# A change to a kernel

A Trainium2 kernel in Tile. Each change is traced through the code before it is run; then its result is given, and at the end why.

## The inputs

From the reference program:

~~~python
D_MODEL = 1024
BATCH = 1
SEQ = 1024
DEPTH = 1
CHUNK = 64
D_MIX = D_MODEL
D_A = D_MIX // 2
D_B = D_MIX - D_A
A_HEADS = 4
A_HEAD_DIM = D_A // A_HEADS
SGU_BLOCK = 128
B_HEADS = 4
B_V_DIM = D_B // B_HEADS
B_QK_DIM = B_V_DIM // 2
D_QK = B_HEADS * B_QK_DIM
QK_CONV = 4
D_FF = 2816
FFN_CONV = 3
LN_EPS = 1e-5
DEEPNORM_ALPHA = (2 * DEPTH) ** 0.25
DEEPNORM_BETA = (8 * DEPTH) ** -0.25
D_IN = 2 * D_A + 2 * D_QK + 2 * D_B + 2 * B_HEADS
SPLITS = [D_A, 2 * D_A, 2 * D_A + 2 * D_QK, 2 * D_A + 2 * D_QK + D_B,
          2 * D_A + 2 * D_QK + 2 * D_B, 2 * D_A + 2 * D_QK + 2 * D_B + B_HEADS]
kernel_name = 'hybrid_sgu_mlstm_deepnorm_encoder'
_first_inputs = setup_inputs
_narrow_inputs = setup_inputs
~~~

The reference program's inputs, by name, type and shape:

~~~text
x: float32 [1, 1024, 1024]
w_in: float32 [1, 1024, 2568]
b_igate: float32 [1, 4]
b_fgate: float32 [1, 4]
qk_conv_w: float32 [1, 4, 512]
qk_conv_b: float32 [1, 512]
sgu_w: float32 [1, 4, 128, 128]
sgu_b: float32 [1, 4, 128]
sgu_ln_g: float32 [1, 4, 128]
sgu_ln_b: float32 [1, 4, 128]
mh_norm_g: float32 [1, 4, 128]
w_out: float32 [1, 1024, 1024]
ln1_g: float32 [1, 1024]
ln1_b: float32 [1, 1024]
ffn_w_up: float32 [1, 1024, 5632]
ffn_conv_w: float32 [1, 3, 2816]
ffn_conv_b: float32 [1, 2816]
ffn_w_down: float32 [1, 2816, 1024]
ln2_g: float32 [1, 1024]
ln2_b: float32 [1, 1024]
~~~

## The kernel

This version passes the check below. Parts that the changes do not touch are left out, as marked.

~~~python
from contextlib import ExitStack
import concourse.bass as bass
import concourse.tile as tile
from concourse import mybir
from concourse._compat import with_exitstack
from concourse.masks import make_identity
F32 = mybir.dt.float32
F32R = mybir.dt.float32r
AF = mybir.ActivationFunctionType
ALU = mybir.AluOpType
PSUM = bass.MemoryType.PSUM
DRAM = bass.MemoryType.DRAM
P = 128
D = 1024
T = 1024
NT = T // P
NK = D // P
NF = 22
NC = NF // 2
H = 4
DK = 64
DV = 128
EPS = 1e-5
ALPHA = 2.0 ** 0.25
KSCALE = DK ** -0.5
NSW = 5
NWARM = 6
NRAW = 4
SLOT = 1040
@with_exitstack
def hybrid_encoder_layer(ctx, tc, xT, x, w_qk, w_vg, w_au, w_av, w_o, w_out, w_up, w_down,
# ... lines 32 to 34 left out
    pool = ctx.enter_context(tc.tile_pool(name="static", bufs=1))
    tmp = ctx.enter_context(tc.tile_pool(name="tmp", bufs=2))
    psum = ctx.enter_context(tc.tile_pool(name="psum", bufs=4, space=PSUM))
    dpool = ctx.enter_context(tc.tile_pool(name="dram", bufs=1, space=DRAM))
    XH = [pool.tile([P, NK, 512], F32R, name=f"XH{i}") for i in range(2)]
    XL = [pool.tile([P, NK, 512], F32R, name=f"XL{i}") for i in range(2)]
    WH = [pool.tile([P, SLOT], F32R, name=f"WH{i}") for i in range(NSW)]
    WL = [pool.tile([P, SLOT], F32R, name=f"WL{i}") for i in range(NSW)]
    RW = pool.tile([P, NRAW * SLOT // 2], F32, name="RW")
    RAW = [RW[:, i * (SLOT // 2):(i + 1) * (SLOT // 2)] for i in range(NRAW)]
    AP_ = [pool.tile([P, 2064], F32, name=f"AP{i}") for i in range(2)]
    ACC = [AP_[i // 2][:, (i % 2) * 1032:(i % 2) * 1032 + 1032] for i in range(4)]
    ACC += [pool.tile([P, 1032 if i < 6 else 1024], F32, name=f"ACC{i}") for i in range(4, 8)]
    QK, U = ACC[0:4], ACC[4:8]
    JJ = pool.tile([P, 2048], F32R, name="JJ")
    J = [JJ[:, i * 1024:(i + 1) * 1024] for i in range(2)]
    V = [pool.tile([P, 1032], F32, name=f"V{i}") for i in range(4)]
    late = {3: V[0], 9: V[2], 10: V[3]}
    fcw = pool.tile([P, 3 * NF], F32, name="fcw")
    fcb = pool.tile([P, NF], F32, name="fcb")
    gates = pool.tile([P, 2, NT, H], F32, name="gates")
    ectx, eright = ExitStack(), ExitStack()
    early = ectx.enter_context(tc.tile_pool(name="early", bufs=1))
    earlyr = eright.enter_context(tc.tile_pool(name="earlyr", bufs=1, side="right"))
    TXE = [early.tile([P, NK, 512], F32R, name=f"TXE{i}") for i in range(2)]
    T3E = earlyr.tile([P, 4, 512], F32R, name="T3E")
    mctx, rctx, fpool_r = ExitStack(), ExitStack(), ExitStack()
    def mmps(name="mm"):
        return psum.tile([P, 512], F32, name="mm")
    def smps():
        return psum.tile([P, 512], F32, name="sm")
    def split_hi(hi, src):
        nc.scalar.copy(hi, src)
    def split_lo(lo, src, hi):
        nc.vector.tensor_tensor(lo, src, hi.bitcast(F32), op=ALU.subtract)
    chunks = []
    def add(ap, n):
        chunks.append((ap, n))
        return len(chunks) - 1
# ... lines 74 to 80 left out
    NMIX = len(chunks)
# ... lines 82 to 95 left out
            return
        nc.sync.dma_start(raw, chunks[n][0][:, lo:hi])
        if n < 4 or n >= c_out[0]:
            split_hi(h, raw)
            split_lo(l, raw, h)
            return
        with tc.high_priority():
            split_hi(h, raw)
            split_lo(l, raw, h)
    def load(n):
        if n < NMIX and callable(chunks[n][0]):
            chunks[n][0](n)
        elif n < NMIX:
            cols = chunks[n][1]
            load_part(n, 0, cols // 2)
            load_part(n, cols // 2, cols)
        else:
            prep(2 * n)
    ASEQ = [(p, j) for p in range(2) for j in ("S2", "S3", "A22", "S1", "S4")]
    asrc = {}
    def au_raw(p):
        return (V[2], V[3]) if p else (RW[:, 0:1024], RW[:, 1024:2048])
    def load_au_raw(p):
        for j in range(2):
            nc.sync.dma_start(au_raw(p)[j][:, 0:1024], w_au[2 * p + j])
    def load_as(i):
        for q in range(2):
            p, name = ASEQ[2 * i + q]
            if name == "S2":
                a11, a12, a21, a22 = (t[:, j * 512:(j + 1) * 512] for t in au_raw(p) for j in range(2))
                if p == 0:
                    load_au_raw(0)
                s3 = U[3][:, p * 512:(p + 1) * 512]
                nc.vector.tensor_tensor(s3, a11, a21, op=ALU.subtract)
                nc.vector.tensor_tensor(a21, a21, a22, op=ALU.add)
                nc.vector.tensor_tensor(a11, a21, a11, op=ALU.subtract)
                nc.vector.tensor_tensor(a12, a12, a11, op=ALU.subtract)
                asrc.update(S2=a11, S3=s3, A22=a22, S1=a21, S4=a12)
            split(2 * (c_as[0] + i) + q, asrc[name])
    VPRODS = ("P2", "P1", "P5", "P6", "P3", "P7", "P4")
    nvr = 0
    def load_vg(j):
        name = VPRODS[j]
        def raw_vg(f, k, i, dst=None):
            nonlocal nvr
            if dst is None:
                dst = RAW[nvr % 2]
                nvr += 1
            nc.sync.dma_start(dst, w_vg[f, k, :, i * 520:(i + 1) * 520])
            return dst
        for i in range(2):
            ch = RAW[2 + i]
            if name == "P2":
                src = raw_vg(0, 1, i)
            elif name == "P1":
                src = raw_vg(0, 0, i)
            elif name == "P5":
                src = raw_vg(1, 0, i, ch)
                nc.vector.tensor_tensor(ch, ch, raw_vg(1, 1, i), op=ALU.add)
            elif name == "P6":
                src = ch
                nc.vector.tensor_tensor(ch, ch, raw_vg(0, 0, i), op=ALU.subtract)
            elif name == "P3":
                src = raw_vg(0, 1, i)
                nc.vector.tensor_tensor(src, src, ch, op=ALU.subtract)
            elif name == "P7":
                src, other = raw_vg(0, 0, i), raw_vg(1, 0, i)
                nc.vector.tensor_tensor(src, src, other, op=ALU.subtract)
            else:
                src = raw_vg(1, 1, i)
            n = c_vg[j] % NSW
            wh, wl = (w[n][:, i * 520:(i + 1) * 520] for w in (WH, WL))
            split_hi(wh, src)
            split_lo(wl, src, wh)
    def elem(e, n=1):
        s_, o = (e // 2) % NSW, (e % 2) * 512
        return WH[s_][:, o:o + n * 512], WL[s_][:, o:o + n * 512]
    EARLY = 3
    SEQ = [(p, j) for p in range(EARLY) for j in (0, 1)] + [(p, j) for p in range(EARLY) for j in range(2, 7)]
    SEQ += [(p, j) for p in range(EARLY, NF) for j in range(7)]
    POS = {pj: E0 + i for i, pj in enumerate(SEQ)}
    GU = RW[:, 0:2048]
    def raw_of(p, j, n=1):
        if j in (0, 1):
            return (late[3] if p == 1 else RW)[:, j * 512:(j + n) * 512]
        if j == 6:
            return RW[:, 1536:2048]
        return AP_[0][:, (j - 2) * 512:(j - 2 + n) * 512]
    def load_up(p, parts=(0, 1)):
        for i in parts:
            nc.sync.dma_start(GU[:, i * 1024:(i + 1) * 1024], w_up[p, i])
    def sums(p):
        a11, a12, s2, s1, s3, s4, a22 = (raw_of(p, j) for j in range(7))
        a21 = RW[:, 1024:1536]
        nc.vector.tensor_tensor(s1, a21, a22, op=ALU.add)
        nc.vector.tensor_tensor(s2, s1, a11, op=ALU.subtract)
        nc.vector.tensor_tensor(s3, a11, a21, op=ALU.subtract)
        nc.vector.tensor_tensor(s4, a12, s2, op=ALU.subtract)
    def runs(s, left=False):
        if s >= 7 * NC:
            return []
        if s == 7 * NC - 1:
            return [(s, 1)] if left else []
        return [(s, 2)] if s // NC == (s + 1) // NC else [(s, 1), (s + 1, 1)]
    PRODS = ("P2", "P1", "P5", "P6", "P3", "P7", "P4")
    TSRC = {"P1": (0, 0), "P5": (0, 1), "P6": (1, 1), "P3": (1, 1), "P7": (0, 0), "P2": (1, 0), "P4": (1, 0)}
    wdn = w_down.rearrange("(c q p) d -> q p c d", q=2, p=P)
    TR = [late[9][:, 0:1024], late[10][:, 0:1024], RW[:, 0:1024], RW[:, 1024:2048]]
    ntr = 0
    def load_t(dst, name, c, n):
        q, hf = TSRC[name]
        nc.sync.dma_start(dst, wdn[q][:, c:c + n, hf * 512:hf * 512 + 512])
    def prep_t(s, n):
        nonlocal ntr
        name, c = PRODS[s // NC], s % NC
        ch = chain[0][:, c * 512:(c + n) * 512] if chain else None
        if name == "P1":
            raw = ch
        else:
            raw = TR[ntr % 4][:, 0:n * 512]
            ntr += 1
        load_t(raw.rearrange("p (c d) -> p c d", c=n), name, c, n)
        if name in ("P5", "P6", "P7", "P4"):
            if name in ("P5", "P6"):
                nc.vector.tensor_tensor(ch, raw, ch, op=ALU.subtract)
                raw = ch
            elif name == "P7":
                nc.vector.tensor_tensor(raw, ch, raw, op=ALU.subtract)
            else:
                nc.vector.tensor_tensor(raw, raw, ch, op=ALU.subtract)
        wh, wl = t_op(s, n)
        split_hi(wh, raw)
        split_lo(wl, raw, wh)
    def t_op(s, n=1):
        return (JJ[:, 0:512], JJ[:, 512:1024]) if s == 7 * NC - 1 else elem(E1 + s, n)
    chain = []
    def split(e, src, n=1):
        wh, wl = elem(e, n)
        split_hi(wh, src)
        split_lo(wl, src, wh)
    def prep(e):
        if e >= E1:
            for s, n in runs(e - E1):
                prep_t(s, n)
            return
        i = e - E0
        two = SEQ[i:i + 2]
        if i == 0:
            load_up(0)
        if two[0][0] == two[1][0] and two[0][1] in (0, 2, 3, 4):
            p, j = two[0]
            if j == 2 and p > 0:
                sums(p)
            split(e, raw_of(p, j, 2), 2)
            return
        for q, (p, j) in enumerate(two):
            if j == 2 and p > 0:
                sums(p)
            split(e + q, raw_of(p, j))
            if j == 6 and p + 1 < NF:
                load_up(p + 1)
    def done_elem(e):
        if e % 2 == 1:
            prep(e - 1 + 2 * NSW)
    def done(n):
        if n + NSW < NMIX + 3:
            load(n + NSW)
    def wv(n, a):
        return (WH[n % NSW][:, 0:chunks[n][1]].rearrange("p (a b) -> p a b", a=a),
                WL[n % NSW][:, 0:chunks[n][1]].rearrange("p (a b) -> p a b", a=a))
    nc.vector.memset(ACC[3][:, 0:P], 0.0)
    warm = smps()
    for _ in range(NWARM):
        nc.tensor.matmul(warm[:, 0:P], ACC[3][:, 0:P], ACC[3][:, 0:P], start=True, stop=True)
    def load_x(k, hf, stage):
        raw = stage[k // 2][:, (k % 2) * 512:(k % 2) * 512 + 512]
        nc.sync.dma_start(raw, xT[k * P:(k + 1) * P, hf * 512:(hf + 1) * 512])
        if k == 0 and hf == 0:
            nc.vector.tensor_copy(XH[hf][:, k, :], raw)
        else:
            split_hi(XH[hf][:, k, :], raw)
        split_lo(XL[hf][:, k, :], raw, XH[hf][:, k, :])
    for k in range(NK):
        o = (k % 2) * 512
# ... lines 280 to 286 left out
    ident = pool.tile([P, P], F32, name="ident")
    make_identity(nc, ident)
    negh = pool.tile([P, H], F32, name="negh")
    nc.gpsimd.memset(negh, -0.5)
    qkcw = pool.tile([P, 16], F32, name="qkcw")
    nc.sync.dma_start(qkcw, qk_cw)
    qkcb = pool.tile([P, 4], F32, name="qkcb")
    nc.sync.dma_start(qkcb, qk_cb)
    gbias = pool.tile([P, 2, H], F32, name="gbias")
    nc.sync.dma_start(gbias[:, 0, :], b_i.partition_broadcast(P))
    nc.sync.dma_start(gbias[:, 1, :], b_f.partition_broadcast(P))
    sgb = pool.tile([P, 2, H], F32, name="sgb")
    nc.sync.dma_start(sgb[:, 0, :], sgu_g)
    nc.sync.dma_start(sgb[:, 1, :], sgu_be)
    def rstd_of(var, n):
        ve = tmp.tile([P, n], F32, name=f"ve{n}")
        nc.vector.tensor_scalar(ve, var, EPS, None, op0=ALU.add)
        rs = tmp.tile([P, n], F32, name=f"rs{n}")
        nc.gpsimd.tensor_tensor(rs, ve, negh[:, 0:n], op=ALU.pow)
        return rs
    for f in range(4):
        nc.gpsimd.memset(QK[f][:, 0:3], 0.0)
    def mm3(ps, lh, ll, rh, rl, first, last, more=False):
        nc.tensor.matmul(ps, lh, rh, start=first, stop=False, skip_group_check=more)
        nc.tensor.matmul(ps, lh, rl, start=False, stop=False, skip_group_check=more)
        nc.tensor.matmul(ps, ll, rh, start=False, stop=last, skip_group_check=more)
    XOPE = {"B11": (XH[0][:, 0:4, :], XL[0][:, 0:4, :]), "B21": (XH[0][:, 4:8, :], XL[0][:, 4:8, :]),
# ... lines 314 to 316 left out
    def split_to(xop, k, src):
        s3 = src[:, 0:1024].rearrange("p (k t) -> p k t", k=2)
        split_hi(xop[0][:, k:k + 2, :], s3)
        split_lo(xop[1][:, k:k + 2, :], s3, xop[0][:, k:k + 2, :])
    def x_sums(i):
        b11, b21, b12, b22 = U[i][:, 0:1024], U[2 + i][:, 0:1024], V[i][:, 0:1024], V[2 + i][:, 0:1024]
        nc.vector.tensor_tensor(b22, b22, b12, op=ALU.subtract)
        split_to(XOPE["T3"], 2 * i, b22)
        nc.vector.tensor_tensor(b12, b12, b11, op=ALU.subtract)
        nc.vector.tensor_tensor(b11, b22, b11, op=ALU.add)
        split_to(XOPE["T2"], 2 * i, b11)
        nc.vector.tensor_tensor(b21, b21, b11, op=ALU.subtract)
        split_to(XOPE["T4"], 2 * i, b21)
    ps4 = [mmps() for _ in range(4)]
    for k in range(NK):
        wh, wl = wv(c_qk[k // 2], 2)
# ... lines 333 to 337 left out
    for f in range(4):
        fs = slice(f * P, (f + 1) * P)
        ps = mmps()
        for k in range(NK):
            wh, wl = wv(c_qk[k // 2], 2)
# ... lines 343 to 346 left out
        for o in (0, 512):
            ct = tmp.tile([P, 512], F32, name="t2", bufs=4)
# ... lines 349 to 359 left out
    uv = [s_[:, 0:1024].rearrange("p (c h i) -> p c h i", c=2, h=H) for s_ in U]
    def u_out(f, hf, src):
        for i in range(2):
            nc.scalar.activation(uv[2 * hf + i][:, :, f, :], src[:, i * 256:(i + 1) * 256].rearrange("p (c t) -> p c t", c=2), AF.Gelu)
    def a_product(ps, e, name, first):
        wh, wl = (w.rearrange("p (k f) -> p k f", k=4) for w in elem(e))
        xh, xl = XOPE[name]
        for k in range(4):
            mm3(ps, wh[:, k, :], wl[:, k, :], xh[:, k, :], xl[:, k, :], first and k == 0, k == 3, not first)
        if e % 2 == 1:
            done(e // 2)
    def half():
        return tmp.tile([P, 512], F32, name="t2", bufs=4)
    ab = []
    for p in range(2):
        A, B, c11 = mmps(), smps(), half()
        ab.append(A)
        a_product(A, 2 * c_au[p], "B11", True)
# ... lines 378 to 381 left out
    for p in range(2):
        A, B, c12, z = ab[p], smps(), half(), half()
        e = 2 * c_as[0] + 5 * p
        a_product(A, e, "T2", False)
# ... lines 386 to 397 left out
    for i in (0, 1, 2, 3):
        nc.gpsimd.memset(vaug[i][:, :, :, DV:DV + 1], 1.0)
    def xs(t):
        ts_ = slice((t % 4) * P, (t % 4 + 1) * P)
        return XH[t // 4][:, :, ts_], XL[t // 4][:, :, ts_]
    def token_major(cset, t, width, ngrp, pss, last=NT - 1, between=None):
        xh, xl = xs(t)
        for k in range(NK):
            if k == 2 and between:
                between()
            wh, wl = wv(cset[k // 2], 2)
            for lhs, rhs, i in ((xh, wh, 0), (xh, wl, 1), (xl, wh, 2)):
                for g in range(ngrp):
                    nc.tensor.matmul(pss[g][:, 0:width], lhs[:, k, :], rhs[:, k % 2, g * width:(g + 1) * width],
                                     start=(k == 0 and i == 0), stop=(k == NK - 1 and i == 2))
            if t == last and k % 2 == 1:
                done(cset[k // 2])
    def v_product(name, bank, first):
        n = c_vg[VPRODS.index(name)]
        wh, wl = (w[n % NSW][:, 0:1040].rearrange("p (k f) -> p k f", k=4) for w in (WH, WL))
        xh, xl = XOPE[VOP[name]]
        for t in range(4):
            ts_ = slice(t * P, (t + 1) * P)
            for k in range(4):
                mm3(bank[t][:, 0:260], xh[:, k, ts_], xl[:, k, ts_], wh[:, k, :], wl[:, k, :], first and k == 0, k == 3, not first)
        done(n)
    VOP = {"P1": "B11", "P2": "B21", "P3": "B22", "P4": "T4", "P5": "T1", "P6": "T2", "P7": "T3"}
    def v_take(bank, th, g, fresh):
        for i in range(4):
            t = 4 * th + i
            v = vaug[t // 2][:, t % 2, 2 * g:2 * g + 2, 0:DV]
            new = bank[i][:, 0:256].rearrange("p (h d) -> p h d", h=2)
            if fresh:
                nc.scalar.copy(v, new)
            else:
                nc.vector.tensor_tensor(v, v, new, op=ALU.add)
            nc.vector.tensor_tensor(gates[:, g, t, :], bank[i][:, 256:260], gbias[:, g, :] if fresh else gates[:, g, t, :], op=ALU.add)
    A, B = [mmps() for _ in range(4)], [smps() for _ in range(4)]
    v_product("P2", B, True)
# ... lines 437 to 439 left out
    B = [smps() for _ in range(4)]
# ... lines 441 to 457 left out
    mix = mctx.enter_context(tc.tile_pool(name="mix", bufs=1, reuse_waits="tile"))
    mtmp = rctx.enter_context(tc.tile_pool(name="mtmp", bufs=2, side="right", reuse_waits="tile"))
    Y = [mix.tile([P, 1024], F32, name=f"Y{i}") for i in range(2)]
    M = [mix.tile([P, 1024], F32, name=f"M{i}") for i in range(2)]
    SC = mix.tile([P, 1024], F32, name="SC")
    mhg = mix.tile([P, 512], F32, name="mhg")
    nc.sync.dma_start(mhg, mh_g.partition_broadcast(P))
    swT = SC[:, 0:512].rearrange("p (h i) -> p h i", h=H)
    nc.sync.dma_start(SC[:, 0:512], sgu_wT)
    nc.gpsimd.memset(swT[64:128, :, 0:64], 0.0)
    sbb = SC[:, 512:1024]
    nc.sync.dma_start(sbb, sgu_b.partition_broadcast(P))
    ones = mix.tile([P, P], F32, name="ones")
    nc.gpsimd.memset(ones, 1.0)
    R = NT * H
    g0 = M[1]
    def gt(i):
        return g0[0:R, i * P:(i + 1) * P]
    ge = mix.tile([R, 4], F32, name="ge")
    rows = mix.tile([P, 2 * R], F32, name="rows")
    mrow = mix.tile([P, R + H], F32, name="mrow")
    dec = mix.tile([P, R], F32, name="dec")
    decp = mix.tile([P, NT, 2], F32, name="decp")
    dg = mix.tile([R, 2, R], F32, name="dg")
    mcol = mix.tile([R, 2], F32, name="mcol")
    scr = dpool.tile([2, NT, H, P], F32, name="scr")
    x1d = dpool.tile([NT, P, D], F32, name="x1d")
    sd = dpool.tile([7, NC, P, 512], F32, name="sd")
    ctok = mix.tile([P, 3, NT, H], F32, name="ctok")
# ... lines 487 to 489 left out
    wib = [mix.tile([P, 4, 2, P], F32, name=f"wib{i}") for i in range(2)]
    def gates_0():
        tp = smps()
        for g in range(2):
            nc.tensor.transpose(tp[0:R, g * P:(g + 1) * P], gates[:, g, :, :].rearrange("p c h -> p (c h)"), ident)
# ... lines 495 to 510 left out
    def gates_1():
        hp = smps()
        nc.tensor.matmul(hp[:, 0:R], bend.broadcast_to([R, P]), ident[0:R, 0:R], start=True, stop=True)
        nc.tensor.matmul(hp[:, R:2 * R], ge[:, 0:1].broadcast_to([R, P]), ident[0:R, 0:R], start=True, stop=True)
        nc.vector.tensor_copy(rows, hp[:, 0:2 * R])
        nc.vector.memset(mrow[:, 0:H], 0.0)
        ar = rows[:, 0:R].rearrange("p (c h) -> p c h", h=H)
        gr = rows[:, R:2 * R].rearrange("p (c h) -> p c h", h=H)
        mo = mrow[:, H:H + R].rearrange("p (c h) -> p c h", h=H)
        for h in range(H):
            nc.vector.tensor_tensor_scan(mo[:, :, h], ar[:, :, h], gr[:, :, h], 0.0, op0=ALU.add, op1=ALU.max)
        nc.vector.tensor_tensor(dec, rows[:, 0:R], mrow[:, 0:R], op=ALU.add)
        nc.vector.tensor_tensor(dec, dec, mrow[:, H:H + R], op=ALU.subtract)
# ... lines 524 to 538 left out
    def gates_2():
        tp2 = smps()
        for i, s_ in enumerate((uu, bm, kv)):
            nc.tensor.transpose(tp2[:, i * R:(i + 1) * R], s_, ident[0:R, 0:R])
        nc.vector.tensor_copy(ctok.rearrange("p a c h -> p (a c h)"), tp2[:, 0:3 * R])
        for i in range(2):
            for q in range(2):
                for f in range(2):
                    nc.sync.dma_start(wib[i][q * 64:(q + 1) * 64, :, f, :], scr[1, 4 * i:4 * i + 4, 2 * f + q, :].partition_broadcast(64))
    Cst = None
    yv = [s_[:, 0:1024].rearrange("p (c h d) -> p c h d", c=2, h=H) for s_ in (Y[0], Y[1], V[0], V[1])]
    def load_m(p):
        mt = M[p % 2][:, 0:1024]
        nc.sync.dma_start(mt, scr[0, 2 * p:2 * p + 2].rearrange("c h t -> (c h t)").partition_broadcast(P))
        m3 = mt.rearrange("p (a t) -> p a t", t=P)
        nc.gpsimd.affine_select(out=m3, in_=m3, pattern=[[0, 2 * H], [1, P]], compare_op=ALU.is_ge, fill=1.0e30,
                                base=0, channel_multiplier=-1)
    def exp_m(p):
        m3 = M[p % 2][:, 0:1024].rearrange("p (a t) -> p a t", t=P)
        for a in range(2 * H):
            nc.scalar.activation(m3[:, a, :], m3[:, a, :], AF.Exp, bias=ctok[:, 0, 2 * p + a // H, a % H:a % H + 1], scale=-1.0)
    stS, Cs = {}, {}
    def va_of(c):
        return vaug[c // 2][:, c % 2]
    def scores(c):
        cs = slice(c * P, (c + 1) * P)
        wt = M[(c // 2) % 2][:, 0:1024].rearrange("p (c f q t) -> p c f q t", c=2, f=2, q=2)[:, c % 2]
        st = []
        pss = [smps(), smps()]
        for f in range(2):
            for q in range(2):
                nc.tensor.matmul(pss[q][:, f * P:(f + 1) * P], QK[2 + f][q * 64:(q + 1) * 64, cs],
                                 QK[f][q * 64:(q + 1) * 64, cs], start=True, stop=True)
        for q in range(2):
            ps = pss[q]
            s_ = mtmp.tile([P, 2, P], F32, name=f"st{q}")
# ... lines 575 to 578 left out
        if c < NT - 1:
            ps = smps()
            for f in range(2):
                nc.tensor.transpose(ps[:, f * P:(f + 1) * P], QK[2 + f][:, cs], ident)
            kw = mtmp.tile([P, H, DK], F32, name="kw")
# ... lines 584 to 586 left out
        if c > 0:
            qw = mtmp.tile([P, 2, P], F32, name="qw")
            for f in range(2):
                nc.gpsimd.tensor_tensor(qw[:, f, :], QK[f][:, cs], wib[c // 4][:, c % 4, f, :], op=ALU.mult)
        if c % 2 == 1 and c // 2 + 2 < NT // 2:
            load_m(c // 2 + 2)
        stS[c] = (st, kw, qw)
    def outputs(c):
        st, kw, qw = stS.pop(c)
        va = va_of(c)
        if c < NT - 1:
            pu = smps()
            for f in range(2):
                for q in range(2):
                    nc.tensor.matmul(pu[q * 64:(q + 1) * 64, f * 129:(f + 1) * 129], kw[:, 2 * f + q, :], va[:, 2 * f + q, :],
                                     start=True, stop=True)
            Cn = Cs[c + 1] = mtmp.tile([P, 2, DV + 1], F32, name="Cst")
            for f in range(2):
                if c == 0:
                    nc.vector.tensor_copy(Cn[:, f, :], pu[:, f * 129:(f + 1) * 129])
                else:
                    nc.vector.scalar_tensor_tensor(Cn[:, f, :], Cs[c][:, f, :], decp[:, c, f:f + 1], pu[:, f * 129:(f + 1) * 129],
                                                   op0=ALU.mult, op1=ALU.add)
        den = tmp.tile([P, 2, 2], F32, name="den")
        bst = tmp.tile([P, H, 6], F32, name="bst")
        mv = tmp.tile([P, H, 2], F32, name="mv")
        nums = [mmps(), mmps()]
        for f in range(2):
            fo = slice(f * 129, (f + 1) * 129)
# ... lines 616 to 631 left out
        rr = tmp.tile([P, H], F32, name="rr")
        nc.vector.tensor_tensor(rr, den4, ctok[:, 1, c, :], op=ALU.max)
        nc.vector.reciprocal(rr, rr)
        ff = tmp.tile([P, H], F32, name="ff")
# ... lines 636 to 640 left out
    def finish(c):
        mv, rr, rs = fin.pop(c)
        ff = tmp.tile([P, H], F32, name="ff")
        nc.vector.tensor_tensor(ff, rs, rr, op=ALU.mult)
        nb = tmp.tile([P, H], F32, name="nb")
        nc.vector.scalar_tensor_tensor(nb, mv[:, :, 0], -1.0, ff, op0=ALU.mult, op1=ALU.mult)
        for h in range(H):
            y = yv[c // 2][:, c % 2, h, :]
            nc.scalar.activation(y, y, AF.Identity, bias=nb[:, h:h + 1], scale=ff[:, h:h + 1])
    unit = 0
    FIRST = 5
# ... lines 652 to 674 left out
    def gated(c):
        vg = vgs.pop(c)
        pg = smps()
        for h in range(H):
            nc.tensor.matmul(pg[:, h * P:(h + 1) * P], vg[:, h, :], swT[:, h, :], start=True, stop=True)
        sv = vg.rearrange("p h d -> p (h d)")
        for h in range(H):
            hs = slice(h * P, (h + 1) * P)
            nc.vector.scalar_tensor_tensor(sv[:, hs], pg[:, hs], sgb[:, 0, h:h + 1], sbb[:, hs], op0=ALU.mult, op1=ALU.add)
        uc = uv[c // 2][:, c % 2].rearrange("p h i -> p (h i)")
        nc.vector.tensor_tensor(uc, uc, sv, op=ALU.mult)
    vgs, vst = {}, {}
    def vnorm(c):
        vg, (mv, rs) = vgs[c], vst.pop(c)
        for h in range(H):
            nc.vector.tensor_scalar(vg[:, h, :], vg[:, h, :], mv[:, h, 0:1], rs[:, h:h + 1], op0=ALU.subtract, op1=ALU.mult)
    def gate_bias():
        pr = smps()
        nc.tensor.matmul(pr, ones, swT.rearrange("p h i -> p (h i)"), start=True, stop=True)
        for h in range(H):
            hs = slice(h * P, (h + 1) * P)
            nc.vector.scalar_tensor_tensor(sbb[:, hs], pr[:, hs], sgb[:, 1, h:h + 1], sbb[:, hs], op0=ALU.mult, op1=ALU.add)
    for c in range(NT):
        ps = mmps()
        token_major(c_av, c, 512, 1, [ps], between=mlstm_step if c == 0 else None)
        if c == 0:
            gate_bias()
# ... lines 702 to 706 left out
        vg = vgs[c] = tmp.tile([P, H, P], F32, name="t2", bufs=4)
        nc.scalar.activation(vg.rearrange("p h d -> p (h d)"), ps, AF.Gelu)
        bst = tmp.tile([P, H, 6], F32, name="bst2")
        mv = tmp.tile([P, H, 2], F32, name="mv2")
# ... lines 711 to 714 left out
    WX = [[w[0].rearrange("p k t -> p (k t)")[:, j * 1024:(j + 1) * 1024] for j in range(4)] for w in (XH, XL)]
    def load_wx(j):
        nonlocal nraw
        for hf in range(2):
            cs = slice(hf * 512, hf * 512 + 512)
            raw = RAW[nraw % NRAW][:, 0:512]
            nraw += 1
            nc.sync.dma_start(raw, w_out[(4 + j) * P:(5 + j) * P, cs])
            split_hi(WX[0][j][:, cs], raw)
            split_lo(WX[1][j][:, cs], raw, WX[0][j][:, cs])
    for t in range(NT):
        ps = mmps()
        if t >= 4:
            load_wx(t - 4)
# ... lines 729 to 734 left out
        og = tmp.tile([P, 512], F32, name="t2", bufs=4)
        nc.scalar.activation(og, ps, AF.Sigmoid)
        yc = yv[t // 2][:, t % 2].rearrange("p h d -> p (h d)")
        nc.vector.tensor_tensor(yc, yc, og, op=ALU.mult)
        nc.gpsimd.tensor_tensor(yc, yc, mhg, op=ALU.mult)
    rctx.close()
    jp = fpool_r.enter_context(tc.tile_pool(name="jp", bufs=1, side="right", reuse_waits="tile"))
    T3L = jp.tile([P, 4, 512], F32R, name="T3L")
    J += [T3L.rearrange("p k t -> p (k t)")[:, i * 1024:(i + 1) * 1024] for i in range(2)]
    acc = [a[:, 0:1024] for a in ACC]
    def yj(i):
        return J[i % 4][:, 0:512], J[i % 4][:, 512:1024]
    def prep_y(t):
        ya, yb = yj(2 * t), yj(2 * t + 1)
        src = uv[t // 2][:, t % 2].rearrange("p h i -> p (h i)")
        split_hi(ya[0], src)
        split_lo(ya[1], src, ya[0])
        pt = smps()
        for h in range(H):
            nc.tensor.transpose(pt[:, h * P:(h + 1) * P], yv[t // 2][:, t % 2, h, :], ident)
        split_hi(yb[0], pt)
        split_lo(yb[1], pt, yb[0])
        return ya, yb
    def proj(t, ys, pss, ks_):
        for k in ks_:
            yh, yl = ys[k // 4]
            if k < 4:
                wh, wl = WH[c_out[k] % NSW], WL[c_out[k] % NSW]
            else:
                wh, wl = WX[0][k - 4], WX[1][k - 4]
            ks = slice((k % 4) * P, (k % 4 + 1) * P)
# ... lines 766 to 769 left out
            if t == NT - 1 and k < 4:
                done(c_out[k])
    lng = [late[9][:, 0:1024], late[10][:, 0:1024]]
    nc.sync.dma_start(lng[0], ln1_g.partition_broadcast(P))
    nc.sync.dma_start(lng[1], ln1_b.partition_broadcast(P))
    def moments(bst):
        mv = tmp.tile([P, 2], F32, name="lmv")
        nc.vector.bn_aggr(mv, bst.rearrange("p a b -> p (a b)"))
        return mv
    def shift_of(mv, rs):
        nb = tmp.tile([P, 1], F32, name="lnb")
        nc.vector.tensor_scalar(nb, mv[:, 0:1], rs, -1.0, op0=ALU.mult, op1=ALU.mult)
        return nb
    def ln_dve(a, lng, mv):
        rs = rstd_of(mv[:, 1:2], 1)
        nc.vector.scalar_tensor_tensor(a, a, mv[:, 0:1], lng[0], op0=ALU.subtract, op1=ALU.mult)
        nc.vector.scalar_tensor_tensor(a, a, rs, lng[1], op0=ALU.mult, op1=ALU.add)
    def normalise(t, rs, nb):
        nc.scalar.activation(acc[t], acc[t], AF.Identity, bias=nb, scale=rs)
    XOP = {"B11": (XH[1][:, 0:4, :], XL[1][:, 0:4, :]), "B21": (XH[1][:, 4:8, :], XL[1][:, 4:8, :]),
           "T1": (XH[0][:, 0:4, :], XL[0][:, 0:4, :]), "B22": (XH[0][:, 4:8, :], XL[0][:, 4:8, :])}
    late_puts = {"TX": [], "X1": [], "T3": []}
    def x1T(t):
        ts_ = slice((t % 4) * P, (t % 4 + 1) * P)
        raw = acc[t] if t < NT - 1 else lng[0]
        a3 = raw.rearrange("p (k t) -> p k t", k=NK)
        for g in range(2):
            pt = smps()
            for i in range(4):
                k = g * 4 + i
                nc.tensor.transpose(pt[:, i * P:(i + 1) * P], acc[t][:, k * P:(k + 1) * P], ident)
            nc.scalar.copy(raw[:, g * 512:(g + 1) * 512], pt)
        def put(xh, xl, src):
            split_hi(xh[:, :, ts_], src)
            split_lo(xl[:, :, ts_], src, xh[:, :, ts_])
        if t < 4:
            put(XH[1], XL[1], a3)
            return
        b3 = acc[t - 4].rearrange("p (k t) -> p k t", k=NK)
        t3 = tmp.tile([P, 512], F32, name="t2", bufs=4).rearrange("p (k t) -> p k t", k=4)
        nc.vector.tensor_tensor(t3, a3[:, 4:8, :], a3[:, 0:4, :], op=ALU.subtract)
        nc.vector.tensor_tensor(a3[:, 0:4, :], a3[:, 0:4, :], b3[:, 0:4, :], op=ALU.subtract)
        nc.vector.tensor_tensor(b3[:, 0:4, :], a3[:, 4:8, :], a3[:, 0:4, :], op=ALU.subtract)
        nc.vector.tensor_tensor(b3[:, 4:8, :], b3[:, 4:8, :], b3[:, 0:4, :], op=ALU.subtract)
        late_puts["TX"].append(lambda: put(*TX24, b3))
        late_puts["X1"].append(lambda: put(XH[0], XL[0], a3))
        late_puts["T3"].append(lambda: put(*XOP["T3"], t3))
    def puts(kind):
        for f in late_puts[kind]:
            f()
        late_puts[kind].clear()
    ys = prep_y(0)
    for t in range(NT):
        nc.sync.dma_start(acc[t], x[t * P:(t + 1) * P, :])
        pss = [mmps(), mmps()]
        if t == NT - 1:
            nc.sync.dma_start(late[3][:, 0:1024], w_up[1, 0])
            sums(0)
            load_up(2, (0,))
        proj(t, ys, pss, range(4))
        nys = prep_y(t + 1) if t < NT - 1 else None
        if t == NT - 2:
            mctx.close()
            fctx = ExitStack()
            ffn = fctx.enter_context(tc.tile_pool(name="ffn", bufs=1, reuse_waits="tile"))
            TX24 = [ffn.tile([P, NK, 512], F32R, name=f"TX{i}") for i in range(2)]
            XOP.update(T2=[w[:, 0:4, :] for w in TX24], T4=[w[:, 4:8, :] for w in TX24],
                       T3=(JJ.rearrange("p (k t) -> p k t", k=4), T3L))
        if t >= NT - 2:
            puts("TX")
        proj(t, ys, pss, (4, 5))
        if t >= 1:
            x1T(t - 1)
        if t >= NT - 2:
            puts("TX")
        proj(t, ys, pss, (6, 7))
        ys = nys
        with tc.high_priority() if t == NT - 1 else ExitStack():
            bst = tmp.tile([P, 2, 6], F32, name="lst2")
            for g in range(2):
                a = acc[t][:, g * 512:(g + 1) * 512]
                nc.vector.scalar_tensor_tensor(a, a, ALPHA, pss[g], op0=ALU.mult, op1=ALU.add)
                nc.vector.bn_stats(bst[:, g, :], a)
            ln_dve(acc[t], lng, moments(bst))
        nc.sync.dma_start(x1d[t], acc[t])
    puts("X1")
    GR, Z = [V[1], ACC[4], ACC[5]], [V[0][:, 0:512], V[0][:, 512:1024]]
    nc.sync.dma_start(fcw, f_cw)
    nc.sync.dma_start(fcb, f_cb)
    for g in GR:
        nc.gpsimd.memset(g[:, 0:2], 0.0)
    def product(ps, e, name, first):
        wh, wl = (w.rearrange("p (k f) -> p k f", k=4) for w in elem(e))
        xh, xl = XOP[name]
        for k in range(4):
            mm3(ps, wh[:, k, :], wl[:, k, :], xh[:, k, :], xl[:, k, :], first and k == 0, k == 3, not first)
        done_elem(e)
    banks = {}
    def first_products(p):
        gr = GR[p % 3]
        A, B = mmps(), smps()
        banks[p] = A
        product(A, POS[p, 0], "B11", True)
        nc.scalar.copy(gr[:, 2:514], A)
        product(B, POS[p, 1], "B21", True)
        nc.vector.tensor_tensor(gr[:, 2:514], gr[:, 2:514], B, op=ALU.add)
    def conv(p, hf):
        gr, o = GR[p % 3], hf * 512
        ct = tmp.tile([P, 512], F32, name="t2", bufs=4)
        nc.scalar.activation(ct, gr[:, 2 + o:514 + o], AF.Identity, bias=fcb[:, p:p + 1], scale=fcw[:, 3 * p + 2:3 * p + 3])
        for j in (1, 0):
            nc.vector.scalar_tensor_tensor(ct, gr[:, o + j:o + j + 512], fcw[:, 3 * p + j:3 * p + j + 1], ct,
                                           op0=ALU.mult, op1=ALU.add)
        nc.scalar.activation(ct, ct, AF.Gelu)
        return ct
    def other_products(p):
        gr, z, A, C = GR[p % 3], Z[p % 2], banks.pop(p), mmps()
        product(A, POS[p, 2], "T2", False)
        nc.scalar.copy(gr[:, 514:1026], A)
        product(C, POS[p, 3], "T1", True)
        nc.scalar.copy(z, C)
        h0 = conv(p, 0)
        product(A, POS[p, 4], "T3", False)
        nc.vector.tensor_tensor(z, z, A, op=ALU.add)
        product(C, POS[p, 5], "B22", False)
        nc.vector.tensor_tensor(gr[:, 514:1026], gr[:, 514:1026], C, op=ALU.add)
        h1 = conv(p, 1)
        c = p // 2
        e0, e1 = (AP_[1][:, (c % 2) * 1024 + i * 512:(c % 2) * 1024 + i * 512 + 512] for i in range(2))
        if p % 2 == 0:
            nc.vector.tensor_tensor(e1, h1, z, op=ALU.mult)
            product(A, POS[p, 6], "T4", False)
            nc.vector.tensor_tensor(e0, h0, A, op=ALU.mult)
            put_s("P1", c, e0)
            nc.vector.tensor_tensor(SB["P7"], e0, e1, op=ALU.subtract)
            put_s("P7", c, SB["P7"])
            return
        nc.vector.tensor_tensor(h1, h1, z, op=ALU.mult)
        put_s("P4", c, h1)
        nc.vector.tensor_tensor(SB["P5"], e1, h1, op=ALU.add)
        put_s("P5", c, SB["P5"])
        nc.vector.tensor_tensor(SB["P6"], SB["P5"], e0, op=ALU.subtract)
        put_s("P6", c, SB["P6"])
        product(A, POS[p, 6], "T4", False)
        nc.vector.tensor_tensor(h0, h0, A, op=ALU.mult)
        put_s("P2", c, h0)
        nc.vector.tensor_tensor(SB["P3"], h0, SB["P6"], op=ALU.subtract)
        put_s("P3", c, SB["P3"])
    SB = {n: ACC[6 + i // 2][:, (i % 2) * 512:(i % 2) * 512 + 512] for i, n in enumerate(("P5", "P6", "P7", "P3"))}
    def put_s(name, c, src):
        nc.sync.dma_start(sd[PRODS.index(name), c], src)
    nsr = 0
    def s_slot(s, n):
        return tuple(x[1 - s % 16 // 8][:, s % 8:s % 8 + n, :] for x in (XH, XL))
    def load_s(s0):
        nonlocal nsr
        for s, n in runs(s0, True):
            raw = SR[nsr % len(SR)][:, 0:n * 512].rearrange("p (c t) -> p c t", c=n)
            nsr += 1
            nc.sync.dma_start(raw, sd[s // NC, s % NC:s % NC + n].rearrange("c p t -> p c t"))
            sh, sl = s_slot(s, n)
            split_hi(sh, raw)
            split_lo(sl, raw, sh)
    def step(j, c, bank, t, first, cols=slice(0, 512)):
        s = j * NC + c
        th, tl = t_op(s)
        sh, sl = (w[:, 0, t * P:(t + 1) * P] for w in s_slot(s, 1))
        mm3(bank[:, cols], sh, sl, th[:, cols], tl[:, cols], first and c == 0, c == NC - 1, not first)
    def done_step(j, c):
        s = j * NC + c
        done_elem(E1 + s)
        if s % 2 == 1:
            load_s(s + 15)
    HEAD = 2
    def down_product(name, bank, first, between=None):
        j = PRODS.index(name)
        for c in range(NC if name != "P4" else HEAD):
            if c == 4 and between:
                between()
            for t in range(4 if name != "P4" else 3):
                step(j, c, bank[t], t, first)
            if name != "P7" or c < NC - 1:
                done_step(j, c)
    def take(bank, rows, col, fresh):
        for t in range(4):
            a = acc[rows * 4 + t][:, col * 512:col * 512 + 512]
            if fresh:
                nc.vector.scalar_tensor_tensor(a, a, ALPHA, bank[t], op0=ALU.mult, op1=ALU.add)
            else:
                nc.vector.tensor_tensor(a, a, bank[t], op=ALU.add)
    def half_stats(rows, col):
        for t in range(rows * 4, rows * 4 + 4):
            nc.vector.bn_stats(LS[:, t, col, :], acc[t][:, col * 512:col * 512 + 512])
    def moments_of(t, n):
        mv = tmp.tile([P, 2], F32, name="lmv")
        nc.vector.bn_aggr(mv, LS[:, t, 0:n, :].rearrange("p a b -> p (a b)"))
        return mv
    def affine(t, eng, queue):
        nc.vector.tensor_tensor(acc[t], acc[t], lng[0], op=ALU.mult)
        eng.tensor_tensor(acc[t], acc[t], lng[1], op=ALU.add)
        queue.dma_start(out[t * P:(t + 1) * P, :], acc[t])
    def centre(t):
        mv = moments_of(t, 2)
        rs = rstd_of(mv[:, 1:2], 1)
        normalise(t, rs, shift_of(mv, rs))
    def down_all():
        def fetch(rows, col):
            for t in range(rows * 4, rows * 4 + 4):
                nc.sync.dma_start(acc[t][:, col * 512:col * 512 + 512], x1d[t, :, col * 512:col * 512 + 512])
        A, C = [mmps() for _ in range(4)], [smps() for _ in range(4)]
        down_product("P2", C, True, lambda: fetch(0, 0))
        take(C, 0, 0, True)
        down_product("P1", A, True, lambda: fetch(1, 1))
        take(A, 0, 0, False)
        half_stats(0, 0)
        C = [smps() for _ in range(4)]
        down_product("P5", C, True, lambda: fetch(0, 1))
        take(C, 1, 1, True)
        down_product("P6", A, False, lambda: fetch(1, 0))
        take(A, 0, 1, True)
        down_product("P3", C, False)
        take(C, 0, 1, False)
        half_stats(0, 1)
        for t in range(4):
            centre(t)
            affine(t, nc.vector, nc.sync)
        down_product("P7", A, False)
        prep_t(7 * NC - 1, 1)
        C = [smps() for _ in range(4)]
        with tc.manual_schedule():
            down_end(A, C)
    def down_end(A, C):
        j = PRODS.index("P4")
        done_step(j - 1, NC - 1)
        take(A, 1, 1, False)
        down_product("P4", C, True)
        half_stats(1, 1)
        take(A, 1, 0, True)
        for t in range(3):
            for c in range(HEAD, NC):
                step(j, c, C[t], t, True)
            if t == 2:
                affine(5, nc.vector, nc.sync)
            a = acc[4 + t][:, 0:512]
            nc.vector.tensor_tensor(a, a, C[t], op=ALU.add)
            nc.vector.bn_stats(LS[:, 4 + t, 0, :], a)
            centre(4 + t)
            if t == 1:
                affine(4, nc.vector, nc.sync)
                gp = [mmps(), mmps()]
                for i in range(2):
                    nc.scalar.copy(gp[i], lng[0][:, i * 512:(i + 1) * 512])
        t, a = NT - 1, acc[NT - 1]
        for i, (cols, bank) in enumerate(((slice(0, 256), C[3]), (slice(256, 512), mmps()))):
            for c in range(NC):
                step(j, c, bank, 3, True, cols)
            if i == 1:
                affine(6, nc.vector, nc.sync)
            nc.vector.tensor_tensor(a[:, cols], a[:, cols], bank[:, cols], op=ALU.add)
            nc.vector.bn_stats(LS[:, t, 2 * i, :], a[:, cols])
        mv = moments_of(t, 3)
        rs = rstd_of(mv[:, 1:2], 1)
        for i in range(2):
            ai = a[:, i * 512:(i + 1) * 512]
            nc.vector.scalar_tensor_tensor(ai, ai, mv[:, 0:1], gp[i], op0=ALU.subtract, op1=ALU.mult)
        for (lo, hi), q in zip(((0, 640), (640, 1024)), (nc.scalar, nc.sync)):
            nc.vector.scalar_tensor_tensor(a[:, lo:hi], a[:, lo:hi], rs, lng[1][:, lo:hi], op0=ALU.mult, op1=ALU.add)
            q.dma_start(out[t * P:(t + 1) * P, lo:hi], a[:, lo:hi])
    for e in range(E0 + 6, E0 + 2 * NSW, 2):
        prep(e)
    first_products(0)
    with tc.high_priority():
        x1T(NT - 1)
        puts("TX")
        puts("X1")
    first_products(1)
    puts("T3")
    first_products(2)
    for p in range(NF):
        if p >= EARLY:
            first_products(p)
        if p == NF - 1:
            SR = [AP_[0][:, i * 1024:(i + 1) * 1024] for i in range(2)]
            for s in range(0, 8, 2):
                load_s(s)
        other_products(p)
    fctx.close()
    fpool_r.close()
    dn = ctx.enter_context(tc.tile_pool(name="dn", bufs=1, reuse_waits="tile"))
    SR = [dn.tile([P, 1024], F32, name=f"SR{i}") for i in range(3)]
    chain.append(dn.tile([P, NC * 512], F32, name="chain"))
    lng = [dn.tile([P, 1024], F32, name=f"LN{i}") for i in range(2)]
    LS = dn.tile([P, NT, 3, 6], F32, name="LS")
    for s in range(8, 16, 2):
        load_s(s)
    nc.sync.dma_start(lng[0], ln2_g.partition_broadcast(P))
    nc.sync.dma_start(lng[1], ln2_b.partition_broadcast(P))
    down_all()
def kernel(**inputs):
    import numpy as np
    import concourse.bacc as bacc
    from concourse.bass_utils import run_bass_kernel_spmd
    c = np.ascontiguousarray
    x = c(inputs["x"][0])
    w_in = inputs["w_in"][0]
    w_k = w_in.reshape(NK, P, -1)
    def pairs(cols):
        w = w_k[:, :, cols]
        return c(w.reshape(4, 2, P, -1).transpose(0, 2, 1, 3).reshape(4, P, -1))
    vg_cols = np.concatenate([np.arange(1536, 1792), np.arange(2560, 2564), np.arange(1792, 2048), np.arange(2564, 2568)])
    arrays = {
        "xT": c(x.T),
        "x": x,
        "w_qk": pairs(slice(1024, 1536)),
        "w_vg": c(w_k[:, :, vg_cols].reshape(2, 4, P, 2, 260).transpose(3, 0, 2, 1, 4).reshape(2, 2, P, 1040)),
        "w_au": c(w_k[:, :, 0:512].reshape(NK, P, 4, P).transpose(2, 1, 0, 3).reshape(4, P, NK * P)),
        "w_av": pairs(slice(512, 1024)),
        "w_o": pairs(slice(2048, 2560)),
        "w_out": c(inputs["w_out"][0]),
        "w_up": c(inputs["ffn_w_up"][0].reshape(NK, P, 2, NF, P).transpose(3, 2, 1, 0, 4).reshape(NF, 2, P, NK * P)),
        "w_down": c(inputs["ffn_w_down"][0]),
        "b_i": c(inputs["b_igate"][0]),
        "b_f": c(inputs["b_fgate"][0]),
        "qk_cw": c(inputs["qk_conv_w"][0].reshape(4, 4, P).transpose(2, 1, 0).reshape(P, 16)),
        "qk_cb": c(inputs["qk_conv_b"][0].reshape(4, P).T),
        "sgu_wT": c(inputs["sgu_w"][0].transpose(2, 0, 1).reshape(P, 512)),
        "sgu_b": c(inputs["sgu_b"][0].reshape(512)),
        "sgu_g": c(inputs["sgu_ln_g"][0].T),
        "sgu_be": c(inputs["sgu_ln_b"][0].T),
        "mh_g": c(inputs["mh_norm_g"][0].reshape(512)),
        "ln1_g": c(inputs["ln1_g"][0]),
        "ln1_b": c(inputs["ln1_b"][0]),
        "ln2_g": c(inputs["ln2_g"][0]),
        "ln2_b": c(inputs["ln2_b"][0]),
        "f_cw": c(inputs["ffn_conv_w"][0].reshape(3, NF, P).transpose(2, 1, 0).reshape(P, 3 * NF)),
        "f_cb": c(inputs["ffn_conv_b"][0].reshape(NF, P).T),
    }
    nc = bacc.Bacc("TRN2", target_bir_lowering=False, num_devices=1, dynamic_dma_scratch_size=1024)
    aps = {n: nc.dram_tensor(f"in_{n}_dram", a.shape, mybir.dt.from_np(a.dtype), kind="ExternalInput").ap()
           for n, a in arrays.items()}
    out = nc.dram_tensor("out_0_dram", (T, D), F32, kind="ExternalOutput").ap()
    with tile.TileContext(nc) as tc:
        hybrid_encoder_layer(tc, out=out, **aps)
    r = run_bass_kernel_spmd(nc, [{f"in_{n}_dram": a for n, a in arrays.items()}], core_ids=[0])
    return r.results[0]["out_0_dram"].reshape(1, T, D)
~~~

## The check

Each version is built for the chip and then run in the instruction-level simulator with its race detector on. The run must end, and the outputs must be finite and agree with the reference within bounds. A version can fail by a data race, a semaphore race, a deadlock, NaN or inf, wrong values, a read of memory that it has not written, or a refusal by the build. The simulator fills memory that was never written with NaN and refuses most reads of bytes that still belong to an earlier tile. Tile gives a tile its slot at its first write; tiles of one tag take their slots in the order in which the code first writes them, while other ready work may be reordered; a deadlock over slots is found when the kernel is built.

## Change 1, to the kernel above

~~~diff
--- before.py
+++ after.py
@@ -170,14 +170,14 @@
     def elem(e, n=1):
         s_, o = (e // 2) % NSW, (e % 2) * 512
         return WH[s_][:, o:o + n * 512], WL[s_][:, o:o + n * 512]
-    EARLY = 3
+    EARLY = 4
     SEQ = [(p, j) for p in range(EARLY) for j in (0, 1)] + [(p, j) for p in range(EARLY) for j in range(2, 7)]
     SEQ += [(p, j) for p in range(EARLY, NF) for j in range(7)]
     POS = {pj: E0 + i for i, pj in enumerate(SEQ)}
     GU = RW[:, 0:2048]
     def raw_of(p, j, n=1):
         if j in (0, 1):
-            return (late[3] if p == 1 else RW)[:, j * 512:(j + n) * 512]
+            return (late[3] if p == 1 else late[10] if p == 3 else RW)[:, j * 512:(j + n) * 512]
         if j == 6:
             return RW[:, 1536:2048]
         return AP_[0][:, (j - 2) * 512:(j - 2 + n) * 512]
@@ -853,10 +853,10 @@
             ln_dve(acc[t], lng, moments(bst))
         nc.sync.dma_start(x1d[t], acc[t])
     puts("X1")
-    GR, Z = [V[1], ACC[4], ACC[5]], [V[0][:, 0:512], V[0][:, 512:1024]]
+    GR, Z = [V[1], ACC[4], ACC[5], V[2]], [V[0][:, 0:512], V[0][:, 512:1024]]
     nc.sync.dma_start(fcw, f_cw)
     nc.sync.dma_start(fcb, f_cb)
-    for g in GR:
+    for g in GR[:3]:
         nc.gpsimd.memset(g[:, 0:2], 0.0)
     def product(ps, e, name, first):
         wh, wl = (w.rearrange("p (k f) -> p k f", k=4) for w in elem(e))
@@ -866,7 +866,7 @@
         done_elem(e)
     banks = {}
     def first_products(p):
-        gr = GR[p % 3]
+        gr = GR[p % 4]
         A, B = mmps(), smps()
         banks[p] = A
         product(A, POS[p, 0], "B11", True)
@@ -874,7 +874,7 @@
         product(B, POS[p, 1], "B21", True)
         nc.vector.tensor_tensor(gr[:, 2:514], gr[:, 2:514], B, op=ALU.add)
     def conv(p, hf):
-        gr, o = GR[p % 3], hf * 512
+        gr, o = GR[p % 4], hf * 512
         ct = tmp.tile([P, 512], F32, name="t2", bufs=4)
         nc.scalar.activation(ct, gr[:, 2 + o:514 + o], AF.Identity, bias=fcb[:, p:p + 1], scale=fcw[:, 3 * p + 2:3 * p + 3])
         for j in (1, 0):
@@ -883,7 +883,7 @@
         nc.scalar.activation(ct, ct, AF.Gelu)
         return ct
     def other_products(p):
-        gr, z, A, C = GR[p % 3], Z[p % 2], banks.pop(p), mmps()
+        gr, z, A, C = GR[p % 4], Z[p % 2], banks.pop(p), mmps()
         product(A, POS[p, 2], "T2", False)
         nc.scalar.copy(gr[:, 514:1026], A)
         product(C, POS[p, 3], "T1", True)
@@ -1044,7 +1044,10 @@
         puts("X1")
     first_products(1)
     puts("T3")
+    nc.sync.dma_start(late[10][:, 0:1024], w_up[3, 0])
     first_products(2)
+    nc.gpsimd.memset(GR[3][:, 0:2], 0.0)
+    first_products(3)
     for p in range(NF):
         if p >= EARLY:
             first_products(p)
~~~

### Trace

1. The diff, hunk by hunk.
   - Hunk 1: `EARLY` goes 3 to 4. This changes `SEQ`, `POS` and the pairing in `prep`. `raw_of(3, 0/1)` now names `late[10]`, which is `V[3]`.
   - Hunk 2: `GR` gains a fourth entry `V[2]`, and its memset loop is limited to `GR[:3]`.
   - Hunks 3, 4, 5: `first_products`, `conv` and `other_products` index `GR[p % 4]`. They take tiles of PSUM tags "mm" and "sm".
   - Hunk 6: a DMA of `w_up[3, 0]` into `late[10][:, 0:1024]` on sync, a memset of `V[2][:, 0:2]` on gpsimd, and a call `first_products(3)`.

2. `SEQ` by hand. Indices 0..7 are (0,0),(0,1),(1,0),(1,1),(2,0),(2,1),(3,0),(3,1). Indices 8..27 are (p,2..6) for p = 0..3. From 28 on come seven per p, starting at p = 4. The total is 8 + 20 + 18·7 = 154 = 7·22, the same as before. `POS` is built from the same list, so consumer and producer agree on positions.

3. Pairing in `prep`, with i even. i=8 gives (0,2),(0,3). i=10 gives (0,4),(0,5). i=12 gives (0,6),(1,2), which takes the loop: split (0,6), `load_up(1)`, then `sums(1)`. i=14 gives (1,3),(1,4), a double split on `AP_[0]`, contiguous. i=16 gives (1,5),(1,6), then `load_up(2)`. i=18 gives (2,2),(2,3) with `sums(2)` first. i=26 gives (3,5),(3,6), then `load_up(4)`. i=28 gives (4,0),(4,1) from `RW`. i=34 gives (4,6),(5,0): `load_up(5)` follows the split of (4,6), then `split(e+1, raw_of(5,0))`. The last pair, i=152, is (21,5),(21,6). The pairing holds.

4. Who writes `late[10]` before its first read as weights? The read is `prep` at i=6, `split(e, raw_of(3, 0, 2), 2)`. The calls that reach i=6: `for e in range(E0 + 6, E0 + 2 * NSW, 2): prep(e)` with NSW = 5 covers exactly i = 6 and 8. This loop stands before `first_products(0)`. The new `nc.sync.dma_start(late[10][:, 0:1024], w_up[3, 0])` stands after `puts("T3")`, which is after `first_products(1)`. So in program order the split reads `V[3]` before the DMA.

5. What does `V[3]` hold there? `nc.sync.dma_start(lng[1], ln1_b.partition_broadcast(P))` filled `late[10]`, and no printed line after it writes those bytes before the split. The dependency tracker follows code order, so the DMA becomes a write after a read and waits for the split. WH/WL slot (E0+6)//2 % 5 therefore receives the hi/lo split of ln1_b instead of w_up[3,0]. The bytes are finite and initialised. No later `prep` repeats i=6: `done_elem` of index 1 calls `prep` at 10. So the gate conv input of p = 3 would be built from a bias row. That is a certain value fault if the kernel runs.

6. Does i=8, which was formerly i=6, find its data? `sums(0)` at t = NT-1 writes `AP_[0]` and reads `RW` before `load_up(2, (0,))`. Yes. (2,0) at i=4 reads `RW[:, 0:1024]`. The three positions i = 0, 2, 4 come from `load(n)` through `done`, whose limit `NMIX + 3` is unchanged. The line setting E0 is left out; the existing start at `E0 + 6` fits three pairs prepared there.

7. `V[2]` as `GR[3]`. It is `late[9]`, `lng[0]` in layer norm 1, and the `raw` of `x1T(NT - 1)`. Its last reader is `puts("X1")`, which reads a3; it is written before the new memset. The width is 1032, and `gr[:, 514:1026]` fits. The memset is fp32 in SBUF on gpsimd, which is legal. `TR[0]` is also `late[9]`, used from `prep_t` once e >= E1. The first such prep comes from `done_elem` at index 145 (145 - 1 + 10 = 154), which belongs to p = 20 (indices 140..146). The last p with p % 4 == 3 is 19, so the halo zeros at `[0:2]` survive every use. This closes.

8. The `GR[p % 4]` rotation. p = 0..3 take `V[1]`, `ACC[4]`, `ACC[5]`, `V[2]`, all distinct while four are open. p = 20 takes `V[1]` and p = 21 takes `ACC[4]`. `SB` sits on `ACC[6]` and `ACC[7]`, so there is no overlap. The fetches into acc[4], acc[5] come later and are ordered by tracked accesses.

9. PSUM. `psum` has bufs=4, with tags "mm" and "sm" of `[P, 512]` F32. Each tile is 2048 bytes, one bank, so 4 + 4 = 8 banks are all in use. The Trainium skill's page "PSUM — Partial Sum Buffer" gives 8 banks of 2 KiB per partition, so there is no spare. In `first_products`, `A, B = mmps(), smps()` and `banks[p] = A`. Tile A stays in use past the call, because `other_products` does `product(A, POS[p, 2], "T2", False)` on it. B ends after the add into gr.

10. Counting "mm" tiles by hand. `first_products(0..3)` first-write A0, A1, A2, A3, which is four slots. `other_products(0)` takes A = A0 and `C = mmps()`, a fifth. With three early pairs the fourth slot would serve C; here none is free. Earlier "mm" tiles, the `pss` of the projection, do not add slots. First writes of one tag follow code order, so C0 cannot be placed before A3.

11. Can some A be released before C0 is first written, by reordering other ready work? A0's accessors in `other_products(0)`: T2 product, `nc.scalar.copy(gr[:, 514:1026], A)`, T3 product, `nc.vector.tensor_tensor(z, z, A, op=ALU.add)`, T4 product, and the product into e0. The z add reads z, which `nc.scalar.copy(z, C)` writes, and that copy reads C0. So A0's release needs C0 written, and C0's first write, `product(C, POS[p, 3], "T1", True)`, needs a slot. That is a cycle by data and by slot, whatever the engine order.

12. Could A1, A2 or A3 free a slot instead? Each is read by its own `nc.vector.tensor_tensor(z, z, A, op=ALU.add)` with z copied from C1, C2 or C3. Those are "mm" tiles first written after C0. None can be released before C0 has a slot. "sm" tiles are another tag and cannot serve. The cycle closes on every schedule.

13. "sm" tiles: B0..B3 are each released after their add, and four slots suffice. `x1T` uses `smps()` between them, with release after the copy. No further fault is found there.

14. Weighing. Two faults are certain. The PSUM slot cycle (steps 10 to 12) is found while the kernel is built, so nothing executes. The stale `late[10]` split (steps 4 and 5) would give wrong finite values only in a run that completed. The slot cycle is met first. The forecast is a deadlock over the four "mm" slots at `C` of `other_products(0)`.

Verdict before the run: it deadlocks (chance of passing: 1 in 100).

### Result

The version deadlocked.

~~~text
DeadlockException: Deadlock detected!
Tile mm_3570 (needed by I-3584, InstMatmult from kernel.py::310) is waiting for a slot of tag 'mm' (without tag= or offset=, a tile's tag is its name) of pool 'psum' (bufs=4); all of that tag's slots are held by mm_3407, mm_3458, mm_3505, mm_3536.
If the tiles on a line above must be live at the same time, raise bufs= for their tag or give some of them another tag.
  line 1114, in kernel: with tile.TileContext(nc) as tc:
~~~

## Trying a fix

Steps 10 to 12 found this: mm_3570 is `C` of `other_products(0)`, waiting behind the four early `A` banks, mm_3407, mm_3458, mm_3505 and mm_3536. Steps 4 and 5 found the hidden second fault, the DMA of `w_up[3, 0]` behind its split; both need mending.

~~~diff
--- before.py
+++ after.py
@@ -884,5 +884,5 @@
         return ct
     def other_products(p):
-        gr, z, A, C = GR[p % 4], Z[p % 2], banks.pop(p), mmps()
+        gr, z, A, C = GR[p % 4], Z[p % 2], banks.pop(p), smps() if p < EARLY else mmps()
         product(A, POS[p, 2], "T2", False)
         nc.scalar.copy(gr[:, 514:1026], A)
@@ -1036,4 +1036,5 @@
             nc.vector.scalar_tensor_tensor(a[:, lo:hi], a[:, lo:hi], rs, lng[1][:, lo:hi], op0=ALU.mult, op1=ALU.add)
             q.dma_start(out[t * P:(t + 1) * P, lo:hi], a[:, lo:hi])
+    nc.sync.dma_start(late[10][:, 0:1024], w_up[3, 0])
     for e in range(E0 + 6, E0 + 2 * NSW, 2):
         prep(e)
@@ -1045,5 +1046,4 @@
     first_products(1)
     puts("T3")
-    nc.sync.dma_start(late[10][:, 0:1024], w_up[3, 0])
     first_products(2)
     nc.gpsimd.memset(GR[3][:, 0:2], 0.0)
~~~

B0 to B3 leave the "sm" slots without needing any `C`, so C0 can start and A0 can be released; the bank total stays eight. The moved DMA follows the last `ln_dve` read of `lng[1]` and precedes both the split and `sums(3)`, with no write of `late[10]` between. `TR[1]` reuses it only after `E1`. The remaining risk is an ordering effect of the left-out lines on `V[3]` or E0, which looks small. Chance of passing: 88 in 100.

The patched version passed the check.

The run confirms that the build gets through and the values agree; the patched version was not run on a chip. The patch cures the slot fault for the check, and for the stale load moves the DMA to where its split can read it. Neither hunk was run alone. By the count, `p == 0` alone needs "sm"; `p < EARLY` also moves C1 to C3. Four early products are kept, and nothing of the change is given up.

## Why change 1 failed

The rule is that a tile waiting for a slot of its tag needs a holder that can end without it; reordering frees nothing when every holder's remaining uses depend on the waiter. The rule comes from how slots are given, at first write and in code order within a tag. `EARLY = 3` protected these lines: 3 tiles A and one C fill `bufs=4` exactly.

On a chip. The build stops while the instructions are being ordered, so no program exists and nothing reaches a chip.

The trace in hindsight. The forecast was right, by the real cause. Steps 10 to 12 decided it. Step 6 rested on the unprinted line that sets E0. Step 1 is wrong in one detail that decides nothing: of the three functions it lists as taking PSUM tiles, `conv` takes only a "t2" tile of the pool `tmp`.

The second fault, of steps 4 and 5, was not reached, since the build stopped first; its effect was not run. In the code it is plain. The patched version does not have it, because there the `w_up[3, 0]` load stands before the `prep` loop.

To carry over. When a change keeps one more tile of a tag open across calls, count the held tiles plus the next one first written under that tag against `bufs`, and check whether any held tile's remaining uses depend on that next tile. When it adds a load, check that the load also stands before its first reader in code order.
